# A change to a kernel

A Trainium2 kernel in raw Bass. Each change is traced through the code before it is run; then its result is given, and at the end why.

## The inputs

From the reference program:

~~~python
D_MODEL = 1024
BATCH = 1
SEQ = 1024
DEPTH = 1
HEAD_DIM = 64
BLOCK = 128
A_Q_HEADS = 6
A_KV_HEADS = 2
WINDOW = 128
A_WIDTH = A_Q_HEADS * HEAD_DIM
A_KV_WIDTH = A_KV_HEADS * HEAD_DIM
B_HEADS = 4
B_WIDTH = B_HEADS * HEAD_DIM
DECAY_RANK = 64
ICLR_RANK = 64
GATE_RANK = 128
GN_EPS = 64e-5
C_HEADS = 6
C_WIDTH = C_HEADS * HEAD_DIM
MIX_WIDTH = A_WIDTH + B_WIDTH + C_WIDTH
A_COLS = A_WIDTH + 2 * A_KV_WIDTH
B_COLS = 3 * B_WIDTH + DECAY_RANK + ICLR_RANK + GATE_RANK
C_COLS = 3 * C_WIDTH
IN_COLS = A_COLS + B_COLS + C_COLS
NUM_BUCKETS = 32
MAX_EXACT = NUM_BUCKETS // 2
MAX_DISTANCE = 128
N_EXPERTS = 16
N_GROUPS = 4
EXPERTS_PER_GROUP = N_EXPERTS // N_GROUPS
TOP_K = 2
D_FF_EXPERT = 256
LN_EPS = 1e-5
ALPHA = (2 * DEPTH) ** 0.25
BETA_INIT = (8 * DEPTH) ** -0.25
kernel_name = "hybrid_swa_rwkv7_stickbreak_grouped_moe"
_drawn_inputs = setup_inputs
def setup_inputs(seed: int = 0) -> dict:
    key = jax.random.key(seed)
    ks = iter(jax.random.split(key, 40))
    f32 = jnp.float32
    L = DEPTH
    nrm = lambda shape, s: jax.random.normal(next(ks), shape, f32) * s
    uni = lambda shape, lo, hi: jax.random.uniform(next(ks), shape, f32, lo, hi)
    return {
        "x": nrm((BATCH, SEQ, D_MODEL), 1.0),
        "ln0_g": 1.0 + nrm((D_MODEL,), 0.02),
        "ln0_b": nrm((D_MODEL,), 0.02),
        "w_in": nrm((L, D_MODEL, IN_COLS), D_MODEL ** -0.5),
        "w_out": nrm((L, MIX_WIDTH, D_MODEL), MIX_WIDTH ** -0.5 * BETA_INIT),
        "sinks": nrm((L, A_Q_HEADS), 0.5),
        "rel_bias": nrm((NUM_BUCKETS, A_Q_HEADS), 0.5),
        "shift_mu": uni((L, B_COLS), 0.0, 1.0),
        "decay_w0": uni((L, B_WIDTH), -6.0, -1.0),
        "decay_up": nrm((L, DECAY_RANK, B_WIDTH), 0.5 * DECAY_RANK ** -0.5),
        "iclr_a0": nrm((L, B_WIDTH), 0.1),
        "iclr_up": nrm((L, ICLR_RANK, B_WIDTH), ICLR_RANK ** -0.5),
        "gate_up": nrm((L, GATE_RANK, B_WIDTH), GATE_RANK ** -0.5),
        "k_k": 0.85 + nrm((L, B_WIDTH), 0.05),
        "k_a": 1.0 + nrm((L, B_WIDTH), 0.05),
        "r_k": nrm((L, B_HEADS, HEAD_DIM), 0.1),
        "lnx_g": 1.0 + nrm((L, B_WIDTH), 0.02),
        "lnx_b": nrm((L, B_WIDTH), 0.02),
        "ln1_g": 1.0 + nrm((L, D_MODEL), 0.02),
        "ln1_b": nrm((L, D_MODEL), 0.02),
        "router_w": nrm((D_MODEL, N_EXPERTS), D_MODEL ** -0.5),
        "router_bias": nrm((N_EXPERTS,), 0.01),
        "w_gate": nrm((L, N_EXPERTS, D_MODEL, D_FF_EXPERT), D_MODEL ** -0.5),
        "w_up": nrm((L, N_EXPERTS, D_MODEL, D_FF_EXPERT), D_MODEL ** -0.5),
        "w_down": nrm((L, N_EXPERTS, D_FF_EXPERT, D_MODEL), D_FF_EXPERT ** -0.5 * BETA_INIT),
        "ln2_g": 1.0 + nrm((L, D_MODEL), 0.02),
        "ln2_b": nrm((L, D_MODEL), 0.02),
    }
def setup_inputs(seed=0):
    import zlib
    import numpy as np
    out = dict(_drawn_inputs(seed))
    spreads = {}
    factors = {'sinks': 8.0,
     'decay_up': 3.05,
     'iclr_a0': 2.899,
     'lnx_g': 4.725,
     'lnx_b': 4.782,
     'ln2_g': 2.802,
     'ln2_b': 2.803}
    for name, (base, spread) in spreads.items():
        noise = np.random.default_rng([zlib.crc32(name.encode()), seed]).standard_normal(out[name].shape)
        drawn = base * np.exp(spread * noise) if base else spread * noise
        out[name] = __import__('jax').numpy.asarray(drawn.astype(out[name].dtype))
    for name, factor in factors.items():
        out[name] = (out[name] * factor).astype(out[name].dtype)
    return out
~~~

## The kernel

This version passes the check below. Parts that the changes do not touch are left out, as marked.

~~~python
from contextlib import ExitStack
import numpy as np
import concourse.bass as bass
from concourse import mybir
F32 = mybir.dt.float32
I32 = mybir.dt.int32
F32R = mybir.dt.float32r
U32 = mybir.dt.uint32
ALU = mybir.AluOpType
ACT = mybir.ActivationFunctionType
AX = mybir.AxisListType.X
P = 128
T = 1024
D = 1024
NT, ND = T // P, D // P
HALF = 512
HD = 64
# ... lines 18 to 24 left out
N_B = 8
N_CM = 18
K_TILES = (3, 4, 5, 9)
N_BUCKETS, MAX_EXACT, MAX_DISTANCE, WINDOW = 32, 16, 128, 128
N_TOEPLITZ = 384
NEG = -1e30
CLAMP = 30.0
PC = {}
# ... lines 33 to 54 left out
def bias_constants():
    dist = 255 - np.arange(N_TOEPLITZ)
# ... lines 57 to 61 left out
    hot = (np.arange(N_BUCKETS)[:, None] == bucket[None, :]) & inside[None, :]
    outside = np.broadcast_to(np.where(inside, 0.0, NEG), (N_BUCKETS, N_TOEPLITZ))
    return np.concatenate([hot, outside], axis=1)
CONST = {}
# ... lines 66 to 77 left out
N_LEVELS = 5
class Memory:
    def __init__(self, nc, start, end=229344):
        self.nc, self.at, self.end = nc, start, end
    def put(self, name, shape, dtype=F32):
        t = self.nc.alloc_sbuf_tensor_at(name, shape, dtype, offset=self.at)
        size = 4 * int(np.prod(shape[1:]))
        self.at += -(-size // 32) * 32
        assert self.at <= self.end, (name, self.at)
        return t
def bcast(ap, *dims):
    return bass.AP(ap.tensor, ap.offset, [list(ap.ap[0])] + [list(d) for d in dims])
def normalise_input(nc, ctx, x, ln_rows, w_cm, C, params, x_sb, hT, H, mem):
    sem = lambda n: ctx.enter_context(nc.semaphore(n))
# ... lines 92 to 101 left out
    const_sb, const_d, par_sb, par_d, mask_sb, mask_d = params
    with ExitStack() as inner:
        bank = [inner.enter_context(nc.psum_tensor(f"xT{d}", [P, HALF], F32)) for d in range(ND)]
        with nc.Block() as block:
            @block.sync
            def _(sp):
                for i in range(NT):
                    sp.dma_start(x_sb[:, i, :], x[i * P:(i + 1) * P, :]).then_inc(x_in[i], 16)
                for t in range(2):
                    sp.dma_start(H["w_ring"][:, t, :], w_cm[t]).then_inc(w_in[t], 16)
            @block.scalar
            def _(act):
                act.dma_start(const_sb[:], const_d).then_inc(const_in, 16)
                act.dma_start(par_sb[:], par_d).then_inc(const_in, 16)
                act.dma_start(mask_sb[:], mask_d).then_inc(const_in, 16)
                for k in range(2):
                    act.dma_start(gb[:, k, :], ln_rows[k:k + 1, :].to_broadcast([P, D])).then_inc(rows_in, 16)
                act.wait_ge(const_in, 48)
                for half in range(2):
                    i0 = 4 * half
                    act.wait_ge(aggr, i0 + 4)
                    act.activation(std[:, i0:i0 + 4], mv[:, i0:i0 + 4, 1], ACT.Sqrt, bias=LN_EPS).then_inc(std_done, 1)
                    for d in range(ND):
                        act.wait_ge(xT_done, half * ND + d + 1)
                        act.activation(hT[:, d, half * HALF:(half + 1) * HALF], bank[d][:], ACT.Identity,
                                       bias=C("ln0_b", d), scale=C("ln0_g", d)).then_inc(hT_done, 1)
            @block.vector
            def _(dve):
                for half in range(2):
                    for i in range(4 * half, 4 * half + 4):
                        dve.wait_ge(x_in[i], 16)
                        for k in range(2):
                            dve.bn_stats(stats[:, i, 6 * k:6 * k + 6],
                                         x_sb[:, i, k * HALF:(k + 1) * HALF]).then_inc(stat, 1)
                        dve.wait_ge(stat, 2 * i + 2)
                        dve.bn_aggr(mv[:, i, :], stats[:, i, :]).then_inc(aggr, 1)
                    dve.wait_ge(std_done, half + 1)
                    dve.reciprocal(rstd[:, 4 * half:4 * half + 4], std[:, 4 * half:4 * half + 4]).then_inc(rstd_done, 1)
                    dve.wait_ge(rstd_done, half + 1)
                    for i in range(4 * half, 4 * half + 4):
                        dve.tensor_scalar(x_sb[:, i, :], x_sb[:, i, :], mv[:, i, 0:1], rstd[:, i:i + 1],
                                          ALU.subtract, ALU.mult).then_inc(xn_done, 1)
            @block.tensor
            def _(pe):
                pe.wait_ge(const_in, 48)
                for half in range(2):
                    pe.wait_ge(xn_done, 4 * half + 4)
                    for d in range(ND):
                        if half:
                            pe.wait_ge(hT_done, d + 1)
                        for j in range(4):
                            mm = pe.transpose(bank[d][:, j * P:(j + 1) * P],
                                              x_sb[:, 4 * half + j, d * P:(d + 1) * P], C("ident"))
                        mm.then_inc(xT_done, 1)
PREP = ["scan", "kk", "kk2", "norm0", "norm1", "kfac", "knew", "rk", "recip", "kkn", "bonus0", "bonus1",
        "at", "rt", "ba", "bt", "kt", "pt", "bh", "kh"]
def prep_at(g, name):
    return 1 + g * len(PREP) + PREP.index(name) + 1
def project(nc, ctx, w_cm, w_v, up_d, gate_d, qk_dram, h_dram, C, hT, pm, v_tok, R, H, mem):
    sem = lambda n: ctx.enter_context(nc.semaphore(n))
# ... lines 162 to 192 left out
    with ExitStack() as inner:
        pb = [inner.enter_context(nc.psum_tensor(f"proj{b}", [P, HALF], F32)) for b in range(6)]
        sb = [inner.enter_context(nc.psum_tensor(f"small{b}", [P, HALF], F32)) for b in range(2)]
        with nc.Block() as block:
            @block.sync
            def _(sp):
                sp.dma_start(up_sb[:], up_d).then_inc(up_in, 16)
                sp.dma_start(gate_sb[:], gate_d).then_inc(up_in, 16)
                def store(u):
                    sp.wait_ge(proj_out, 2 * (N_B + u + 1))
                    sp.dma_start(qk_dram[u], stage[:, u % 2, :]).then_inc(stored[u % 2], 16)
# ... lines 204 to 223 left out
            def _(pool):
                pool.wait_ge(H["rows_in"], 32)
                for i in range(NT):
                    pool.wait_ge(H["xn_done"], i + 1)
                    if i >= 2:
                        pool.wait_ge(h_out[i % 2], 16 * (i // 2))
                    pool.tensor_tensor(hb[:, i % 2, :], x_sb[:, i, :], gb[:, 0, :], ALU.mult).then_inc(h_mul, 1)
                    pool.wait_ge(h_mul, i + 1)
                    pool.tensor_tensor(hb[:, i % 2, :], hb[:, i % 2, :], gb[:, 1, :], ALU.add).then_inc(h_done, 1)
            @block.tensor
            def _(pe):
# ... lines 235 to 260 left out
                for g in range(2):
                    cols = slice(g * P, (g + 1) * P)
                    for half in range(2):
                        hs = slice(half * HALF, (half + 1) * HALF)
                        for lhsT, rhs in ((up_sb[0:64, cols], pm[0:64, XWXA, hs]),
                                          (up_sb[64:128, cols], pm[64:128, XWXA, hs]),
                                          (gate_sb[:, cols], pm[:, XG, hs])):
# ... lines 268 to 289 left out
            def _(act):
# ... lines 291 to 318 left out
                for t in range(N_B):
                    copy_out(t)
                    if t == 2:
                        act.wait_ge(mixed, 2)
                        act.activation(pm[0:64, XWXA, :], pm[0:64, XWXA, :], ACT.Tanh).then_inc(squashed, 1)
                        act.activation(pm[:, XG, :], pm[:, XG, :], ACT.Sigmoid).then_inc(squashed, 1)
# ... lines 325 to 337 left out
                for i in range(NT):
                    act.wait_ge(v_done, i + 1)
                    act.copy(v_tok[:, i, :], pb[4 + i % 2][:]).then_inc(v_out, 1)
# ... lines 341 to 348 left out
            def _(dve):
# ... lines 350 to 356 left out
                for t in range(N_B):
# ... lines 358 to 361 left out
                    dve.scalar_tensor_tensor(pm[:, t, :], diff[:], C("mu", t), praw[:, 1:T + 1],
# ... lines 363 to 365 left out
                for g in range(2):
                    r, k, v = (pm[:, (R0, K0, V0)[j] if g == 0 else (R1, K1, V1)[j], :] for j in range(3))
# ... lines 368 to 404 left out
                    dve.tensor_tensor(k, k, Pinv[:, 0:T], ALU.mult).then_inc(prep, 1)
                    dve.tensor_copy(PT[:, g, :], Pe[:, :, CH]).then_inc(prep, 1)
                    dve.wait_ge(v_done, NT)
                    after("pt")
                    dve.tensor_tensor(per_chunk(bh[:, g, :]), per_chunk(bt[:, g, :]), at_PT, ALU.mult).then_inc(prep, 1)
                    dve.tensor_tensor(per_chunk(kh[:, g, :]), per_chunk(k), at_PT, ALU.mult).then_inc(prep, 1)
TURNS = [x for level in range(1, N_LEVELS + 1) for x in (f"T{level}", f"Y{level}", f"X{level}")][:-1]
MADE = ["turn", "A0", "A1", "A2", "A3", "AV", "X0", *TURNS, "GU", "RT", "MT"]
KEPT_ACT = ["a_tok", "bh_tok", "X0", *[x for x in TURNS if x[0] != "Y"], "GU"]
KEPT_DVE = ["kh_tok", "v_tok", "A0", "A1", "A2", "A3", "level0", "XT0", "AV",
# ... lines 415 to 421 stand in the diff
    bh_tok = R["bh_tok"]
    kh_tok = R["kh_tok"]
    v_tok = mem.put("vb_tok", [P, NT, 256])
    Am = mem.put("chunk_products", [P, 2, 4, 512])
    XT = mem.put("inverse_T", [P, 2, 4, P])
    X = mem.put("inverse", [P, 2, 4, P])
    Tm = mem.put("inverse_step", [P, 2, 4, P])
    GU = mem.put("gu", [P, 2, 2, 4, HD])
    RT, S = R["RT"], R["S"]
    MT = mem.put("state_map", [P, 2, 4, P])
    made = [sem("made0"), sem("made1")]
    kept_act = [sem("kept_act0"), sem("kept_act1")]
    kept_dve = [sem("kept_dve0"), sem("kept_dve1")]
    z_done, s_done, y_done, y_out = sem("z_done"), sem("s_done"), sem("y_done"), sem("y_out")
    def cols4(ap):
        return ap.rearrange("p (h t) -> p h t", h=4)
    def part(st, hh, kind, ar):
        at = kind * 256 + ar * P
        return Am[:, st, hh, at:at + P]
    with ExitStack() as inner:
# ... lines 442 to 447 stand in the diff
                    n = i // 2
                    B = bank[3 * st:3 * st + 3]
                    act_has = lambda x: pe.wait_ge(kept_act[st], upto(KEPT_ACT, n, x))
                    dve_has = lambda x: pe.wait_ge(kept_dve[st], upto(KEPT_DVE, n, x))
                    ts = slice(i * P, (i + 1) * P)
                    if name == "turn":
                        if n:
                            pe.wait_ge(kept_dve[st], n * len(KEPT_DVE))
                        for g in range(2):
                            pe.transpose(B[0][:, g * P:(g + 1) * P], AR[:, g, i, 0, :], C("ident"))
                            pe.transpose(B[0][:, (2 + g) * P:(3 + g) * P], bh[:, g, ts], C("ident"))
                            pe.transpose(B[1][:, g * P:(g + 1) * P], kh[:, g, ts], C("ident"))
                            mm = pe.transpose(B[1][:, (2 + g) * P:(3 + g) * P], pm[:, (V0, V1)[g], ts], C("ident"))
                    elif name[0] == "A" and name != "AV":
# ... lines 462 to 465 left out
                        elif hh == 1:
                            dve_has("v_tok")
# ... lines 468 to 471 left out
                        pe.matmul(dst[:, 0:256], pm[e * HD:(e + 1) * HD, (K0, K1)[g], ts], ar, start=True, stop=True)
                        mm = pe.matmul(dst[:, 256:512], bt[e * HD:(e + 1) * HD, g, ts], ar, start=True, stop=True)
                    elif name == "AV":
                        dve_has("A3")
                        for hh in range(4):
                            mm = pe.matmul(B[1][:, hh * HD:(hh + 1) * HD], part(st, hh, 0, 0),
                                           v_tok[:, i, hh * HD:(hh + 1) * HD], start=True, stop=True)
# ... lines 479 to 512 left out
                def outputs_and_state(st, i):
# ... lines 514 to 517 left out
                    for g in range(2):
                        for e in range(2):
# ... lines 520 to 523 left out
                            mm = pe.matmul(dst, v_tok[:, i, hh * HD:(hh + 1) * HD], part(st, hh, 0, 1),
                                           start=False, stop=i == 0, skip_group_check=True)
                    pe.wait_ge(kept_dve[st], upto(KEPT_DVE, n, "MT3"))
                    for cc in range(2):
# ... lines 528 to 539 left out
                        for g in range(2):
# ... lines 541 to 543 left out
                            mm = pe.matmul(dst, kh_tok[rows, i, g * P:(g + 1) * P], v_tok[rows, i, g * P:(g + 1) * P],
# ... lines 545 to 556 left out
            def _(act):
# ... lines 558 to 573 left out
                for i in range(0, NT, 2):
# ... lines 575 to 577 left out
                    for st in range(2):
                        act.wait_ge(y_done, i + st + 1)
                        cols = slice((i + st) * P, (i + st + 1) * P)
                        for g in range(2):
                            ins = act.copy(mixT[:, 3 + g, cols], ybank[:, g * P:(g + 1) * P])
                        ins.then_inc(y_out, 1)
            @block.vector
            def _(dve):
                def step(name, st, i):
# ... lines 587 to 594 left out
                    elif name == "v_tok":
                        dve.tensor_copy(v_tok[:, i, :], B[1][:, 256:512]).then_inc(done, 1)
# ... lines 597 to 614 left out
                    elif name[0] == "Y":
                        was_made(name)
                        level = int(name[1]) - 1
                        dve.copy_predicated(XT[:, st, :, :], bcast(masks[:, level * P:(level + 1) * P], [0, 4], [1, P]),
# ... lines 619 to 626 left out
                        cc, g = q // 2, q % 2
                        dve.scalar_tensor_tensor(MT[:, st, q, :], C("ident"), PT[:, g, 2 * i + cc:2 * i + cc + 1],
                                                 B[cc][:, g * P:(g + 1) * P], ALU.mult, ALU.add).then_inc(done, 1)
                for i in range(0, NT, 2):
                    for name in KEPT_DVE:
                        for st in range(2):
                            step(name, st, i + st)
                    for c in range(2 * i, min(2 * i + 4, NCH - 1)):
                        dve.wait_ge(z_done, c + 1)
                        dve.tensor_tensor(S[:, (c + 1) % 2, :, :], zbank[:, 0:256].rearrange("p (g v) -> p g v", g=2),
# ... lines 637 to 646 stand in the diff
    w = mem.put("weights", [P, ring, HALF])
    acc = mem.put("later_softplus", [P, 3, HALF])
    late_end = mem.at
    zeros = mem.put("zeros", [P, P])
    qa = mem.put("window_qk", [P, 4, T])
    rel = mem.put("rel_bias", [32, 8])
    hot = mem.put("bucket_one_hot", [32, 2, N_TOEPLITZ])
    toep = mem.put("toeplitz_rows", [8, N_TOEPLITZ])
    bias = mem.put("bias", [P, 6, 256])
    sink = mem.put("sink", [P, 8])
    late = Memory(nc, start, late_end)
    L = late.put("logits", [P, 2, 6, 256])
    Pr = late.put("probs", [P, 2, 6, 256])
    PrT = late.put("probs_T", [P, 2, 12, P])
    st = late.put("softmax_stats", [P, 2, 6, 8])
# ... lines 662 to 668 stand in the diff
    RAW, MASKED = -1, 0
    sp_at = lambda u, step: 2 * (u + 1) + step
    acc_done, s_done, w_raw, w_done, av_done, o_out = (sem(f"sb_{n}") for n in ("acc", "s", "w_raw", "w", "av", "o"))
    zero_done, toep_made, toep_kept, toep_out, bias_in = (sem(n) for n in ("zero_done", "toep_made", "toep_kept", "toep_out", "bias_in"))
    l_made, l_kept, stat, stat2, p_done, p_norm, pT_made, pT_kept, o_made, o_kept = (
        sem(f"win_{n}") for n in ("l_made", "l_kept", "stat", "stat2", "p", "p_norm", "pT_made", "pT_kept", "o_made", "o_kept"))
    groups = [(h, qg) for h in range(6) for qg in range(2)]
    diag = [kb >= 4 * qg for _, qg, kb in UNITS]
    first = [kb == 4 * qg + 3 for _, qg, kb in UNITS]
    last = [kb == 0 for _, _, kb in UNITS]
# ... lines 679 to 685 left out
    def norm_part(v):
        g, half = v // 2, v % 2
        hs = slice(half * HALF, (half + 1) * HALF)
        return g, hs, mixT[:, 3 + g, hs]
    NZ = 5
    with ExitStack() as inner:
        gb = inner.enter_context(nc.psum_tensor("norm_bank", [P, HALF], F32))
        zb = [inner.enter_context(nc.psum_tensor(f"z{b}", [P, HALF], F32)) for b in range(NZ)]
        ob = [inner.enter_context(nc.psum_tensor(f"o{b}", [P, HALF], F32)) for b in range(2)]
        tb = zb[NZ - 1]
# ... lines 696 to 710 stand in the diff
                        sp_.wait_ge(toep_kept, 1)
                        sp_.dma_start(toep_dram, toep[0:6, :].unsqueeze(1).to_broadcast([6, P, N_TOEPLITZ])).then_inc(toep_out, 16)
# ... lines 713 to 722 stand in the diff
                    pe.wait_ge(qk_in[t % 2], 32 * (t // 2 + 1))
                    if u >= NZ:
                        pe.wait_ge(w_raw, u - NZ + 1)
                    elif u == NZ - 1:
                        pe.wait_ge(toep_kept, 1)
                    pe.matmul(zb[u % NZ][:, c0[u]:], qk[rows, t % 2, 1, kb * P:(kb + 1) * P],
                              qk[rows, t % 2, 0, qg * HALF + c0[u]:(qg + 1) * HALF],
                              start=True, stop=True).then_inc(z_done, 1)
                def suffix(u):
                    pe.wait_ge(sp_step, sp_at(u, MASKED))
# ... lines 733 to 740 left out
                def values(u):
# ... lines 742 to 745 left out
                        pe.wait_ge(o_out, g - 1)
                    rows = slice((h % 2) * HD, (h % 2 + 1) * HD)
                    pe.matmul(ob[g % 2][rows, c0[u]:], v_tok[:, kb, h * HD:(h + 1) * HD], w[:, u % ring, c0[u]:],
                              start=first[u], stop=last[u], skip_group_check=True).then_inc(av_done, 1)
                def norm(lag, v):
                    if lag == 0:
                        pe.matmul(gb[:], C("head_mean"), norm_part(v)[2], start=True, stop=True).then_inc(mean_done, 1)
                    elif lag == 2:
                        pe.wait_ge(squared, v + 1)
                        pe.wait_ge(centred, v + 1)
# ... lines 756 to 761 stand in the diff
                    if u + 2 < N:
                        scores(u + 2)
                    if u and u - 1 < N:
                        suffix(u - 1)
                    if u >= 2:
                        values(u - 2)
            @block.scalar
            def _(act):
                def weights(u):
                    act.wait_ge(s_done, u + 1)
# ... lines 772 to 790 left out
                        norm(*norm_at[u])
                    if u < N:
                        act.wait_ge(z_done, u + 1)
                        if u >= ring:
                            act.wait_ge(sp_step, sp_at(u - ring, RAW))
                        b = ex[:, u % ring, c0[u]:]
                        act.activation(b, zb[u % NZ][:, c0[u]:], ACT.Exp).then_inc(e_done, 1)
                        act.wait_ge(e_done, u + 1)
                        act.activation(b, b, ACT.Ln, bias=1.0).then_inc(l_done, 1)
                    if u >= 2:
                        weights(u - 2)
# ... lines 802 to 811 stand in the diff
                        if v:
                            dve.wait_ge(gn_done, v)
                        dve.tensor_tensor(yc[:], norm_part(v)[2], gb[:], ALU.subtract).then_inc(centred, 1)
                    if u < N:
                        dve.wait_ge(l_done, u + 1)
                        if u >= ring:
                            dve.wait_ge(s_done, u - ring + 1)
                            dve.wait_ge(acc_done, 2 * adds[u - ring])
                        d = slice(c0[u], c0[u] + P)
                        dve.scalar_tensor_tensor(sp[:, u % ring, c0[u]:], ex[:, u % ring, c0[u]:], CLAMP,
                                                 zb[u % NZ][:, c0[u]:], ALU.min, ALU.max).then_inc(sp_step, 1)
# ... lines 823 to 829 left out
                    if u >= 2:
                        v = u - 2
                        dve.wait_ge(w_raw, v + 1)
                        if diag[v]:
                            dve.copy_predicated(w[:, v % ring, c0[v]:c0[v] + P], masks[:, N_LEVELS * P:(N_LEVELS + 1) * P],
# ... lines 835 to 837 left out
                        if last[v]:
# ... lines 839 to 842 left out
                            dve.tensor_copy(mixT[rows, 5 + h // 2, qg * HALF:(qg + 1) * HALF], ob[g % 2][rows, :]
# ... lines 844 to 874 left out
    with ExitStack() as inner:
        lb = inner.enter_context(nc.psum_tensor("logit_banks", [P, 4 * HALF], F32))
        pTb = inner.enter_context(nc.psum_tensor("prob_banks", [P, 3 * HALF], F32))
        ob = inner.enter_context(nc.psum_tensor("out_bank", [P, HALF], F32))
        blocks = lambda n: (1,) if n == 0 else (0, 1)
        keys = [slice(P, 256) if n == 0 else slice(0, 256) for n in range(NT)]
        with nc.Block() as block:
            @block.tensor
            def _(pe):
                pe.wait_ge(qa_in, 64)
                def logits(n):
# ... lines 886 to 888 left out
                    for e in range(2):
                        rows = slice(e * HD, (e + 1) * HD)
                        for j in range(3):
                            at = e * 2 * HALF + j * 256
                            mm = pe.matmul(lb[:, at + lo:at + 256], qa[rows, j, n * P:(n + 1) * P],
# ... lines 894 to 904 left out
                def outputs(n):
# ... lines 906 to 908 left out
                    for h in range(6):
                        e, j = h // 3, h % 3
                        for kb in blocks(n):
                            mm = pe.matmul(ob[e * HD:(e + 1) * HD, j * P:(j + 1) * P],
                                           v_tok[:, n - 1 + kb, 384 + e * HD:384 + (e + 1) * HD], PrT[:, n % 2, 2 * h + kb, :],
# ... lines 914 to 925 left out
            def _(act):
                def exponentials(n):
                    b = n % 2
                    act.wait_ge(stat, 4 * (n + 1))
                    if n >= 2:
                        act.wait_ge(pT_made, n - 1)
                    for h in range(6):
                        act.activation(Pr[:, b, h, keys[n]], L[:, b, h, keys[n]], ACT.Exp, bias=st[:, b, 1, h:h + 1],
                                       accum_out=st[:, b, 2, h:h + 1])
                    act.activation(st[:, b, 3, 0:6], st[:, b, 3, 0:6], ACT.Exp).then_inc(p_done, 1)
                exponentials(0)
                for n in range(NT):
                    if n + 1 < NT:
                        exponentials(n + 1)
                    act.wait_ge(pT_made, n + 1)
                    if n >= 2:
                        act.wait_ge(o_made, n - 1)
                    if n == 0:
                        act.copy(PrT[:, 0, :, :].rearrange("p (h k) q -> p h k q", k=2)[:, :, 1, :],
                                 pTb[:].rearrange("p (h k q) -> p h k q", h=6, k=2)[:, :, 1, :]).then_inc(pT_kept, 1)
                    else:
                        act.copy(PrT[:, n % 2, :, :].rearrange("p a q -> p (a q)"), pTb[:]).then_inc(pT_kept, 1)
            @block.vector
            def _(dve):
# ... lines 950 to 977 left out
                dve.wait_ge(rel_in, 48)
                logits(0)
                for n in range(NT + 1):
# ... lines 981 to 984 left out
                    if n:
                        dve.wait_ge(o_made, n)
                        dve.tensor_copy(mixT[:, 0:3, (n - 1) * P:n * P],
                                        ob[:, 0:3 * P].rearrange("p (j q) -> p j q", j=3)).then_inc(o_kept, 1)
N_EXPERTS, N_GROUPS, PER_GROUP, TOP_K, FF = 16, 4, 4, 2, 256
MAX_BLOCKS = TOP_K * T // P + N_EXPERTS - 1 + 1
MIN_BLOCKS = TOP_K * T // P
PLAN_ENDS = MAX_BLOCKS + 1
PLAN = PLAN_ENDS + N_EXPERTS
EXPERTS_AT = 108672
W_COLS = 2 * ND * FF + 2 * D
N_WBUF = 3
SPARE_ROW = TOP_K * T
SLOT_BLOCKS = MAX_BLOCKS + 1
# ... lines 999 to 1014 left out
def mix_and_route(nc, ctx, wgu_d, wd_d, h_dram, h1_dram, rows4, rw_d, rb_d, route_d, C, mixT, w_out, w_out_in, K, mem):
    sem = lambda n: ctx.enter_context(nc.semaphore(n))
    h1, rows, gates, slots, plan = K["h1"], K["rows"], K["gates"], K["slots"], K["plan"]
    hb_at = mem.at
    hb = mem.put("h_in", [P, 2, D])
    r_at = mem.at
    r = mem.put("residual", [P, 2, D])
# ... lines 1022 to 1032 left out
    at_place = nc.alloc_sbuf_tensor_at("at_place", [P, TOP_K * NT, P], F32, offset=hb_at)
    in_block = nc.alloc_sbuf_tensor_at("in_block", [P, TOP_K * NT, SLOT_BLOCKS], F32, offset=r_at)
    block_ids = nc.alloc_sbuf_tensor_at("block_ids", [P, TOP_K * NT, SLOT_BLOCKS, 2], F32,
                                        offset=r_at + 4 * TOP_K * NT * SLOT_BLOCKS)
# ... lines 1037 to 1054 left out
    with ExitStack() as inner:
        mb = [inner.enter_context(nc.psum_tensor(f"m{b}", [P, HALF], F32)) for b in range(4)]
        xb = [inner.enter_context(nc.psum_tensor(f"rx{b}", [P, HALF], F32)) for b in range(2)]
        rbk = inner.enter_context(nc.psum_tensor("router_bank", [P, HALF], F32))
        cb = inner.enter_context(nc.psum_tensor("count_bank", [P, HALF], F32))
        with nc.Block() as block:
            @block.sync
            def _(sp):
                for k in range(4):
                    sp.dma_start(rows[:, k, :], rows4[k:k + 1, :].to_broadcast([P, D])).then_inc(par_in, 16)
                sp.dma_start(rw[:].rearrange("p k e -> p (k e)"), rw_d).then_inc(par_in, 16)
                sp.dma_start(rb[:], rb_d.to_broadcast([P, 16])).then_inc(par_in, 16)
                sp.dma_start(rc[:], route_d.to_broadcast([P, N_ROUTE])).then_inc(par_in, 16)
                for i in range(NT):
                    if i >= 2:
                        sp.wait_ge(resid, 2 * (i - 1))
                    sp.dma_start(hb[:, i % 2, :], h_dram[i * P:(i + 1) * P, :]).then_inc(h_in[i % 2], 16)
                    if i >= 2:
                        sp.wait_ge(h1_done, i - 1)
                        sp.dma_start(h1_dram[(i - 2) * P:(i - 1) * P, :], h1[:, i - 2, :]).then_inc(h1_out, 16)
                for i in range(NT - 2, NT):
                    sp.wait_ge(h1_done, i + 1)
                    sp.dma_start(h1_dram[i * P:(i + 1) * P, :], h1[:, i, :]).then_inc(h1_out, 16)
                for e in range(2):
                    load_expert(sp, e, K, wgu_d, wd_d)
                sp.wait_ge(h1_out, 16 * NT)
            @block.tensor
            def _(pe):
                def mix(i, between=None):
                    for half in range(2):
# ... lines 1085 to 1089 left out
                        for k in range(ND):
                            mm = pe.matmul(mb[n % 4][:], mixT[:, k, i * P:(i + 1) * P],
                                           w_out[:, k, half * HALF:(half + 1) * HALF], start=k == 0, stop=k == ND - 1)
# ... lines 1093 to 1105 left out
                pe.wait_ge(w_out_in, 16)
# ... lines 1107 to 1125 left out
            def _(act):
                for i in range(NT):
                    act.wait_ge(ln_aggr, i + 1)
                    act.activation(std[:, i, 0:1], mv[:, i, 1:2], ACT.Sqrt, bias=LN_EPS).then_inc(ln_std, 1)
                    act.wait_ge(xT_made, i + 1)
                    if i:
                        act.wait_ge(r_made, i)
                    for d in range(ND):
                        act.activation(xT[:, d, :], xb[d // 4][:, (d % 4) * P:(d % 4 + 1) * P], ACT.Identity,
                                       bias=C("ln1_b", d), scale=C("ln1_g", d)).then_inc(xT_kept, 1)
                act.wait_ge(r_made, NT)
                act.activation(score[:].rearrange("p i e -> p (i e)"), rbk[:, 0:P], ACT.Sigmoid).then_inc(scored, 1)
            @block.gpsimd
            def _(pool):
                for k in range(TOP_K):
                    pool.iota(ids[:, k, :, 0], pattern=[[P, NT]], base=0, channel_multiplier=1).then_inc(ids_done, 1)
                    pool.iota(ids[:, k, :, 1], pattern=[[P, NT]], base=k * T - SPARE_ROW, channel_multiplier=1).then_inc(ids_done, 1)
                pool.wait_ge(par_in, 16 * 7)
                for i in range(NT):
                    pool.wait_ge(xn, i + 1)
                    pool.tensor_tensor(h1[:, i, :], r[:, i % 2, :], rows[:, 0, :], ALU.mult).then_inc(h1_mul, 1)
                    pool.wait_ge(h1_mul, i + 1)
                    pool.tensor_tensor(h1[:, i, :], h1[:, i, :], rows[:, 1, :], ALU.add).then_inc(h1_done, 1)
# ... lines 1149 to 1321 left out
def load_expert(eng, e, K, wgu_d, wd_d):
# ... lines 1323 to 1325 left out
    eng.dma_start(K["experts"][:, w, n:n + 2 * D], wd_d[e, :, :]).then_inc(K["experts_in"][w], 16)
def experts(nc, ctx, h1_dram, y_dram, wgu_d, wd_d, out, C, K, mem):
    sem = lambda n: ctx.enter_context(nc.semaphore(n))
# ... lines 1329 to 1331 left out
    WD = W[:, :, 2 * ND * FF:2 * ND * FF + 2 * D].rearrange("p w (k f) -> p w k f", k=2)
# ... lines 1333 to 1337 left out
    xg = mem.put("slot_rows", [P, 2, D])
# ... lines 1339 to 1342 left out
    y = mem.put("slot_out", [P, 2, D])
# ... lines 1344 to 1355 left out
    with ExitStack() as inner:
        gub = inner.enter_context(nc.psum_tensor("gu_bank", [P, HALF], F32))
        xb = [inner.enter_context(nc.psum_tensor(f"xg_bank{b}", [P, HALF], F32)) for b in range(2)]
        ab = inner.enter_context(nc.psum_tensor("act_bank", [P, HALF], F32))
        yb = [inner.enter_context(nc.psum_tensor(f"y_bank{b}", [P, HALF], F32)) for b in range(4)]
        with nc.Block() as block:
            @block.sync
            def _(sp):
                load = lambda e: load_expert(sp, e, K, wgu_d, wd_d)
                def signal(e):
                    sp.wait_ge(w_in[weight_buffer(e)], 32 * (e // N_WBUF + 1))
                    sp.nop().then_inc(w_ready, 1)
                load(2)
                signal(0)
                for e in range(N_WBUF, N_EXPERTS):
                    signal(e - N_WBUF + 1)
                    at = PLAN_ENDS + e - N_WBUF
                    sp.wait_ge(stored, sp.value_load(plan[0:1, at:at + 1], min_val=0, max_val=MAX_BLOCKS) + 1)
                    load(e)
                for e in range(N_EXPERTS - N_WBUF + 1, N_EXPERTS):
                    signal(e)
# ... lines 1377 to 1550 left out
def combine(nc, ctx, y_dram, out, K, mem):
    sem = lambda n: ctx.enter_context(nc.semaphore(n))
    h1, rows, gates = K["h1"], K["rows"], K["gates"]
    R = 3
    yg = mem.put("y_rows", [P, R, TOP_K, D])
    f = mem.put("sum", [P, R, D])
    o = mem.put("normed", [P, R, D])
# ... lines 1558 to 1567 left out
        def _(sp):
            def load(i):
                if i >= R:
                    sp.wait_ge(y2_done, i - R + 1)
                for k in range(TOP_K):
                    sp.dma_start(yg[:, i % R, k, :], y_dram[k * T + i * P:k * T + (i + 1) * P, :]
                                 ).then_inc(y_in[i % R], 16)
            for i in range(R):
                load(i)
            for i in range(NT):
                if i + R < NT:
                    load(i + R)
                sp.wait_ge(bias_pool, i + 1)
                sp.wait_ge(bias_dve, i + 1)
                sp.dma_start(out[i * P:(i + 1) * P, :], o[:, i % R, :]).then_inc(o_out[i % R], 16)
            for b in range(R):
                sp.wait_ge(o_out[b], 16 * len(range(b, NT, R)))
        @block.scalar
        def _(act):
            def first(i):
                act.wait_ge(y_in[i % R], 32 * (i // R + 1))
                if i >= R:
                    act.wait_ge(xn, i - R + 1)
                act.activation(f[:, i % R, :], yg[:, i % R, 0, :], ACT.Copy, scale=gates[:, 0, i:i + 1]).then_inc(y1_done, 1)
            first(0)
            for i in range(NT):
                if i + 1 < NT:
                    first(i + 1)
                act.wait_ge(aggr, i + 1)
                act.activation(std[:, i, 0:1], mv[:, i, 1:2], ACT.Sqrt, bias=LN_EPS).then_inc(dev, 1)
                act.wait_ge(shift, i + 1)
                if i >= R:
                    act.wait_ge(o_out[i % R], 16 * (i // R))
                act.activation(o[:, i % R, :], f[:, i % R, :], ACT.Identity, bias=std[:, i, 2:3],
                               scale=std[:, i, 1:2]).then_inc(xn, 1)
        @block.gpsimd
        def _(pool):
            for i in range(NT):
                b = i % R
                pool.wait_ge(xn, i + 1)
                pool.tensor_tensor(o[:, b, :], o[:, b, :], rows[:, 2, :], ALU.mult).then_inc(gain, 1)
                pool.wait_ge(gain, i + 1)
                pool.tensor_tensor(o[:, b, HALF:], o[:, b, HALF:], rows[:, 3, HALF:], ALU.add).then_inc(bias_pool, 1)
        @block.vector
        def _(dve):
            def add_bias(i):
                dve.wait_ge(gain, i + 1)
                dve.tensor_tensor(o[:, i % R, 0:HALF], o[:, i % R, 0:HALF], rows[:, 3, 0:HALF], ALU.add).then_inc(bias_dve, 1)
            for i in range(NT):
                b = i % R
                dve.wait_ge(y1_done, i + 1)
                dve.scalar_tensor_tensor(f[:, b, :], yg[:, b, 1, :], gates[:, 1, i:i + 1], f[:, b, :],
                                         ALU.mult, ALU.add).then_inc(y2_done, 1)
                dve.wait_ge(y2_done, i + 1)
                dve.scalar_tensor_tensor(f[:, b, :], h1[:, i, :], ALPHA, f[:, b, :], ALU.mult, ALU.add).then_inc(f_done, 1)
                dve.wait_ge(f_done, i + 1)
                for k in range(2):
                    dve.bn_stats(stats[:, i, 6 * k:6 * k + 6], f[:, b, k * HALF:(k + 1) * HALF]).then_inc(stat, 1)
                dve.wait_ge(stat, 2 * i + 2)
                dve.bn_aggr(mv[:, i, :], stats[:, i, :]).then_inc(aggr, 1)
                if i >= 2:
                    add_bias(i - 2)
                dve.wait_ge(dev, i + 1)
                dve.reciprocal(std[:, i, 1:2], std[:, i, 0:1]).then_inc(inv, 1)
                dve.wait_ge(inv, i + 1)
                dve.scalar_tensor_tensor(std[:, i, 2:3], mv[:, i, 0:1], -1.0, std[:, i, 1:2],
                                         ALU.mult, ALU.mult).then_inc(shift, 1)
            add_bias(NT - 2)
            add_bias(NT - 1)
def hybrid_decoder(nc, d, out, dbg=None, stop=None):
    h_dram = nc.dram_tensor("h_scratch", [T, D], F32).ap()
    toep_dram = nc.dram_tensor("toeplitz_scratch", [6, P, N_TOEPLITZ], F32).ap()
    h1_dram = nc.dram_tensor("h1_scratch", [T, D], F32).ap()
    y_dram = nc.dram_tensor("y_scratch", [SPARE_ROW + 1, D], F32).ap()
    qk_dram = nc.dram_tensor("qk_scratch", [N_CM - N_B, P, T], F32).ap()
    with ExitStack() as ctx:
        keep = Memory(nc, 17408)
        const_sb = keep.put("const_sb", [P, N_CONST])
        par_sb = keep.put("par_sb", [P, N_PC])
        mask_sb = keep.put("mask_sb", [P, (N_LEVELS + 1) * P], I32)
        def C(name, k=0, n=None):
            if name in CONST:
                at, width = CONST[name]
                return const_sb[:, at:at + width]
            at = PC[name][0] + k
            return par_sb[:, at:at + (n or 1)]
        early = keep.at
        v_tok = keep.put("v_tok", [P, NT, HALF])
        spent = keep.at
        pm = keep.put("mixed_channels", [P, N_B, T])
        R = {"AR": keep.put("ar", [P, 2, NT, 2, P]), "bt": keep.put("bt", [P, 2, T])}
        wv_at = keep.at
        R["bh"], R["kh"] = keep.put("bh", [P, 2, T]), keep.put("kh", [P, 2, T])
        R["wv"] = nc.alloc_sbuf_tensor_at("wv_sb", [P, ND, HALF], F32, offset=wv_at)
        gate_at = keep.at
        R["g"], R["bonus"] = keep.put("gate", [P, 2, T]), keep.put("bonus", [P, 2, T])
        R["PT"] = keep.put("chunk_decay", [P, 2, NCH])
        zone = keep.at
        hT = keep.put("hT", [P, ND, T])
        mixT = nc.alloc_sbuf_tensor_at("mixT", [P, ND, T], F32, offset=zone)
        work = keep.at
        for name, tile in (("bh_tok", 0), ("kh_tok", 5)):
            R[name] = nc.alloc_sbuf_tensor_at(name, [P, NT, 256], F32, offset=zone + tile * 4 * T)
        R["RT"] = nc.alloc_sbuf_tensor_at("r_total", [P, 2, 2, P], F32, offset=zone + 2 * 4 * T)
# ... lines 1672 to 1677 stand in the diff
             "gb": nc.alloc_sbuf_tensor_at("ln0_rows", [P, 2, D], F32, offset=ar_at + 8 * D)}
        for name in ("xn_done", "rows_in"):
            H[name] = ctx.enter_context(nc.semaphore(name))
        H["w_in"] = [ctx.enter_context(nc.semaphore(f"w_in{b}")) for b in range(2)]
        after_ring = work + 8 * ND * P
        late = Memory(nc, early, zone)
        K = {"h1": late.put("h1", [P, NT, D]), "rows": late.put("ln_rows", [P, 4, D]),
             "gates": late.put("gates", [P, 2, NT]), "slots": late.put("slots", [P, 2, NT], I32),
             "plan": late.put("plan", [1, PLAN], I32), "ids": late.put("slot_ids", [P, SLOT_BLOCKS, 2], I32)}
        first = EXPERTS_AT
        step = (work + 4 * ND * D - first) // 8 * 4
        assert late.at < first and first + 4 * W_COLS <= zone and first + 2 * step + 4 * W_COLS <= 229344
        K["experts"] = bass.AP(nc.alloc_sbuf_tensor_at("expert_weights", [P, (2 * step) // 4 + W_COLS], F32, offset=first), 0,
                               [[(2 * step) // 4 + W_COLS, P], [step // 4, N_WBUF], [1, W_COLS]])
        K["experts_in"] = [ctx.enter_context(nc.semaphore(f"expert_in{b}")) for b in range(N_WBUF)]
        stages = {
            "normalise": lambda: normalise_input(
                nc, ctx, d["x"], d["ln_rows"], d["w_cm"], C,
# ... lines 1696 to 1704 stand in the diff
            "experts": lambda: experts(nc, ctx, h1_dram, y_dram, d["w_gate_up"], d["w_down"], out, C, K,
                                       Memory(nc, late.at, first)),
            "combine": lambda: combine(nc, ctx, y_dram, out, K, Memory(nc, late.at)),
        }
        for name, stage in stages.items():
            stage()
            if stop == name:
                break
        if dbg is not None:
            dbg(nc, ctx, dict(hT=hT, pm=pm, ob=mixT[:, 3:5, :], v_tok=v_tok, mixT=mixT, par_sb=par_sb, h_dram=h_dram, qk_dram=qk_dram, h1_dram=h1_dram, **R, **K), out)
def lay_out(v):
# ... lines 1716 to 1723 left out
    for g in range(2):
        for kind in range(3):
            at = 256 * kind + P * g
            b_tiles.append(w[:, b0 + at:b0 + at + P])
            mus.append(mu[at:at + P])
# ... lines 1729 to 1733 left out
    o = v["w_out"][0]
    w_out = np.concatenate([o[HD * (j + 3 * e):HD * (j + 3 * e + 1)] for j in range(3) for e in range(2)] + [o[384:]])
# ... lines 1736 to 1740 left out
    return {
# ... lines 1742 to 1744 left out
        "masks": np.ascontiguousarray(level_masks()),
# ... lines 1746 to 1749 left out
        "w_out": f(w_out.reshape(ND, P, D).transpose(1, 0, 2).reshape(P, ND * D)),
        "w_gate_up": f(np.concatenate([v["w_gate"][0], v["w_up"][0]], axis=2).reshape(N_EXPERTS, ND, P, 2 * FF)
                       .transpose(0, 2, 1, 3).reshape(N_EXPERTS, P, ND * 2 * FF)),
        "w_down": f(v["w_down"][0].reshape(N_EXPERTS, 2, P, D).transpose(0, 2, 1, 3).reshape(N_EXPERTS, P, 2 * D)),
# ... lines 1754 to 1761 left out
def kernel(**inputs):
# ... lines 1763 to 1768 left out
    out = nc.dram_tensor("result", (T, D), F32, kind="ExternalOutput").ap()
    hybrid_decoder(nc, d, out)
    done = run_bass_kernel_spmd(nc, [arrays], core_ids=[0])
    return done.results[0]["result"].reshape(1, T, D)
~~~

## The check

Each version is built for the chip and then run in the instruction-level simulator with its race detector on. The run must end, and the outputs must be finite and agree with the reference within bounds. A version can fail by a data race, a semaphore race, a deadlock, NaN or inf, wrong values, a read of memory that it has not written, or a refusal by the build. The simulator fills memory that was never written with NaN and refuses most reads of bytes that still belong to an earlier tile. The race detector takes semaphore waits and drains, with what follows from them, as order. Queue order serves between TensorE's matmuls and transposes, except in the row-tile case below; on another engine it does not order a compute instruction's write after an earlier compute instruction's read, whatever the distance. It also counts as data races, when nothing orders them, two engines on one PSUM bank and 32-partition quadrant, reads included; two matmuls from different row tiles of one tiling mode into one bank and quadrant; and two Pool instructions in which different Q7 cores both read or both write the same 16 partitions, the cores being counted from each operand's start partition. A wait on an engine's compute instruction covers its earlier compute instructions. Most reads of SBUF or PSUM bytes last written under another tensor's name are refused, padding included.

## Change 1, to the kernel above

~~~diff
--- before.py
+++ after.py
@@ -415,7 +415,7 @@
             *[x for x in TURNS if x[0] == "Y"], "RT", "MT0", "MT1", "MT2", "MT3"]
 def upto(steps, n, name):
     return n * len(steps) + steps.index(name) + 1
-def rwkv(nc, ctx, C, masks, pm, R, mixT, mem):
+def rwkv(nc, ctx, qk_dram, qk, qk_in, C, masks, pm, R, mixT, mem):
     sem = lambda n: ctx.enter_context(nc.semaphore(n))
     AR, bt, bh, kh, gT, PT, bonus = (R[n] for n in ("AR", "bt", "bh", "kh", "g", "PT", "bonus"))
     XR = mem.put("x_rhs", [P, NT, 4, 2, HD])
@@ -442,6 +442,10 @@
         bank = [inner.enter_context(nc.psum_tensor(f"rw{b}", [P, HALF], F32)) for b in range(8)]
         ybank, zbank = bank[6], bank[7]
         with nc.Block() as block:
+            @block.sync
+            def _(sp):
+                for k in range(2):
+                    sp.dma_start(qk[:, 0, k, :], qk_dram[3 * k]).then_inc(qk_in[0], 16)
             @block.tensor
             def _(pe):
                 def step(name, st, i):
@@ -637,10 +641,10 @@
                                           bcast(C("head_ones"), [0, 2], [1, P]), ALU.mult).then_inc(s_done, 1)
 UNITS = [(h, qg, kb) for h in range(6) for qg in range(2) for kb in range(4 * qg + 3, -1, -1)]
 GN_FIRST, GN_EVERY, GN_LAGS = 6, 12, 8
-def attend(nc, ctx, w_out_d, w_out, w_out_in, qk_dram, toep_dram, rel_d, hot_d, sinks_d, C, masks, v_tok, mixT, R, mem, upper):
+def attend(nc, ctx, w_out_d, w_out, w_out_in, qk_dram, toep_dram, rel_d, hot_d, sinks_d, C, masks, v_tok, mixT, R, qk, qk_in, mem, upper):
     sem = lambda n: ctx.enter_context(nc.semaphore(n))
     start = mem.at
-    qk = mem.put("qk", [P, 2, 2, T])
+    mem.at += 4 * 4 * T
     ring = 4
     ex = upper.put("exp_z", [P, ring, HALF])
     sp = mem.put("softplus", [P, ring, HALF])
@@ -662,7 +666,6 @@
     yc, y2 = mem.put("y_centred", [P, HALF]), mem.put("y_squared", [P, HALF])
     mean_done, centred, squared, var_done, log_var, gn_rstd, gn_scaled, gn_gain, gn_bonus, gn_done = (
         sem(f"gn_{n}") for n in ("mean", "centred", "squared", "var", "log_var", "rstd", "scaled", "gain", "bonus", "done"))
-    qk_in = [sem("qk_in0"), sem("qk_in1")]
     qa_in, rel_in = sem("qa_in"), sem("rel_in")
     z_done, e_done, l_done = (sem(f"sb_{n}") for n in ("z", "exp", "log"))
     sp_step = sem("sb_softplus")
@@ -696,15 +699,15 @@
         with nc.Block() as block:
             @block.sync
             def _(sp_):
-                sp_.dma_start(w_out[:].rearrange("p k d -> p (k d)"), w_out_d).then_inc(w_out_in, 16)
                 sp_.dma_start(rel[:, 0:6], rel_d).then_inc(rel_in, 16)
                 sp_.dma_start(hot[:].rearrange("p a m -> p (a m)"), hot_d).then_inc(rel_in, 16)
                 sp_.dma_start(sink[:, 0:6], sinks_d.to_broadcast([P, 6])).then_inc(rel_in, 16)
                 for t in range(3):
                     if t == 2:
                         sp_.wait_ge(av_done, 24)
-                    sp_.dma_start(qk[:, t % 2, 0, :], qk_dram[t]).then_inc(qk_in[t % 2], 16)
-                    sp_.dma_start(qk[:, t % 2, 1, :], qk_dram[3 + t]).then_inc(qk_in[t % 2], 16)
+                    if t:
+                        sp_.dma_start(qk[:, t % 2, 0, :], qk_dram[t]).then_inc(qk_in[t % 2], 16)
+                        sp_.dma_start(qk[:, t % 2, 1, :], qk_dram[3 + t]).then_inc(qk_in[t % 2], 16)
                     if t == 1:
                         for k in range(4):
                             sp_.dma_start(qa[:, k, :], qk_dram[6 + k]).then_inc(qa_in, 16)
@@ -713,10 +716,9 @@
                         sp_.wait_ge(toep_out, 16)
                         sp_.dma_start(bias[:], bass.AP(toep_dram.tensor, 127, [[N_TOEPLITZ - 1, P], [P * N_TOEPLITZ, 6], [1, 256]])
                                       ).then_inc(bias_in, 16)
+                        sp_.dma_start(w_out[:].rearrange("p k d -> p (k d)"), w_out_d).then_inc(w_out_in, 16)
             @block.tensor
             def _(pe):
-                pe.wait_ge(rel_in, 48)
-                pe.matmul(tb[0:6, 0:N_TOEPLITZ], rel[:, 0:6], hot[:, 0, :], start=True, stop=True).then_inc(toep_made, 1)
                 def scores(u):
                     h, qg, kb = UNITS[u]
                     rows, t = slice((h % 2) * HD, (h % 2 + 1) * HD), h // 2
@@ -756,6 +758,8 @@
                         pe.matmul(gb[:], C("head_mean"), y2[:], start=True, stop=True).then_inc(var_done, 1)
                 scores(0)
                 scores(1)
+                pe.wait_ge(rel_in, 48)
+                pe.matmul(tb[0:6, 0:N_TOEPLITZ], rel[:, 0:6], hot[:, 0, :], start=True, stop=True).then_inc(toep_made, 1)
                 for u in range(N + 2):
                     if u in norm_at:
                         norm(*norm_at[u])
@@ -802,10 +806,11 @@
             @block.vector
             def _(dve):
                 dve.memset(zeros[:], 0.0).then_inc(zero_done, 1)
-                dve.wait_ge(toep_made, 1)
-                dve.tensor_tensor(toep[0:6, :], tb[0:6, 0:N_TOEPLITZ], hot[0:6, 1, :], ALU.add).then_inc(toep_kept, 1)
                 dve.wait_ge(zero_done, 1)
                 for u in range(N + 2):
+                    if u == 1:
+                        dve.wait_ge(toep_made, 1)
+                        dve.tensor_tensor(toep[0:6, :], tb[0:6, 0:N_TOEPLITZ], hot[0:6, 1, :], ALU.add).then_inc(toep_kept, 1)
                     if norm_at.get(u, (1, 0))[0] == 0:
                         v = norm_at[u][1]
                         dve.wait_ge(mean_done, v + 1)
@@ -1672,6 +1677,8 @@
         R["S"] = nc.alloc_sbuf_tensor_at("state", [P, 2, 2, P], F32, offset=zone + 2 * 4 * T + 4 * 512)
         w_out = nc.alloc_sbuf_tensor_at("w_out", [P, ND, D], F32, offset=work)
         w_out_in = ctx.enter_context(nc.semaphore("w_out_in"))
+        qk = nc.alloc_sbuf_tensor_at("qk_ahead", [P, 2, 2, T], F32, offset=spent)
+        qk_in = [ctx.enter_context(nc.semaphore(f"qk_in{b}")) for b in range(2)]
         ar_at = spent + 4 * N_B * T
         H = {"x_sb": pm, "w_ring": nc.alloc_sbuf_tensor_at("w_ring", [P, 2, ND * P], F32, offset=work),
              "hb": nc.alloc_sbuf_tensor_at("h_rows", [P, 2, D], F32, offset=ar_at),
@@ -1696,9 +1703,9 @@
                 (const_sb, d["consts"], par_sb, d["params"], mask_sb, d["masks"]), pm, hT, H, Memory(nc, after_ring)),
             "project": lambda: project(nc, ctx, d["w_cm"], d["w_v"], d["up"], d["gate_up"], qk_dram, h_dram, C, hT,
                                        pm, v_tok, R, H, Memory(nc, after_ring)),
-            "rwkv": lambda: rwkv(nc, ctx, C, mask_sb, pm, R, mixT, Memory(nc, work)),
+            "rwkv": lambda: rwkv(nc, ctx, qk_dram, qk, qk_in, C, mask_sb, pm, R, mixT, Memory(nc, work)),
             "attend": lambda: attend(nc, ctx, d["w_out"], w_out, w_out_in, qk_dram, toep_dram, d["rel_bias"], d["bucket_hot"], d["sinks"], C, mask_sb,
-                                     v_tok, mixT, R, Memory(nc, spent, gate_at), Memory(nc, work + 4 * ND * D)),
+                                     v_tok, mixT, R, qk, qk_in, Memory(nc, spent, gate_at), Memory(nc, work + 4 * ND * D)),
             "route": lambda: mix_and_route(nc, ctx, d["w_gate_up"], d["w_down"], h_dram, h1_dram, d["ln_rows"][2:6, :], d["router_w"],
                                            d["router_bias"], d["route"], C, mixT, w_out, w_out_in, K,
                                            Memory(nc, late.at, first)),
~~~

### Trace

1. The hunks, in order.
- `rwkv` gains the arguments `qk_dram, qk, qk_in`.
- `rwkv` gains a sync queue: two DMAs `qk[:, 0, k, :] <- qk_dram[3 * k]`, each adding 16 to `qk_in[0]`.
- `attend` takes `qk, qk_in`; `mem.put("qk", ...)` becomes `mem.at += 4 * 4 * T`.
- The local `qk_in` semaphores of `attend` go.
- The `w_out` load leaves the head of the sync queue; the `qk` loads for `t == 0` go.
- The `w_out` load returns after the `bias` load; the Toeplitz matmul into `tb` and its `rel_in` wait leave the head of the PE queue.
- That wait and matmul return after `scores(0)` and `scores(1)`.
- The DVE `toep` add and its `toep_made` wait move into trip `u == 1`.
- `qk_ahead` `[P, 2, 2, T]` is placed at `offset=spent`; `qk_in` is created at the top.
- The two stage calls pass the new names.

2. Where does `qk_ahead` lie? `spent = keep.at` is taken just before `pm = keep.put("mixed_channels", [P, N_B, T])`, so `pm` starts at `spent`. One `pm` tile is 4 × 1024 = 4096 bytes, and `pm` spans 8 × 4096 = 32768 bytes. `qk_ahead` spans 2 × 2 × 4096 = 16384 bytes, which is `pm` tiles 0 to 3. The old `qk` sat at the same address, `Memory(nc, spent, gate_at)`, but was first written in `attend`, after the `rwkv` block.

3. What do the new DMAs write, and when? For k = 0, `qk[:, 0, 0, :]` is bytes `spent` + 0 to 4095, which is `pm[:, 0, :]`, from `qk_dram[0]`. For k = 1, `qk[:, 0, 1, :]` is bytes 4096 to 8191, which is `pm[:, 1, :]`, from `qk_dram[3]`. The queue holds no `wait_ge`, so both issue as soon as the `rwkv` block opens. Nothing in `rwkv` waits on `qk_in[0]`. Any access of `pm` tile 0 or 1 inside `rwkv` is therefore unordered against a DMA write under another name.

4. Which `pm` tiles does `rwkv` read? The printed reads are `pm[:, (V0, V1)[g], ts]` in the "turn" transposes and `pm[e * HD:(e + 1) * HD, (K0, K1)[g], ts]` in the product matmuls, for i = 0 up to 7. The values of `R0, K0, V0, R1, K1, V1, XWXA, XG` stand in lines left out. Eight names fill eight tiles, four of them read here; the question is which two names own tiles 0 and 1.

5. `lay_out` appends B tiles as `for g`, `for kind in range(3)`: r0, k0, v0, r1, k1, v1. Taken alone as the head of the list, that makes tile 1 equal to K0, which step 4 shows is read by `rwkv`. That would be a conflict.

6. That reading is tested against `project`, and it disagrees with the passing code. The ACT queue runs `if t == 2: act.wait_ge(mixed, 2)` and then applies `Tanh` to `pm[0:64, XWXA, :]` and `Sigmoid` to `pm[:, XG, :]` in place. The DVE loop writes `pm[:, t, :]` for `t in range(N_B)` in order. The activations must see both tiles already mixed, and the wait value is 2 at trip t = 2, when `copy_out` has produced only tiles 0, 1 and 2. The increment of `mixed` is in a line left out, but a tile with index above 2 has not been copied out on this same ACT queue at that point, so it cannot have been mixed. So `XWXA` and `XG` lie among tiles 0 to 2, and a count of 2 over a loop in tile order selects tiles 0 and 1. Step 5 is corrected: the loop in `lay_out` appends after two earlier entries, and r0, k0, v0, r1, k1, v1 take tiles 2 to 7.

7. Are tiles 0 and 1 dead in `rwkv`? Their last printed readers are the low-rank matmuls in `project`: `pm[0:64, XWXA, hs]`, `pm[64:128, XWXA, hs]`, `pm[:, XG, hs]`. Their results reach `rwkv` through `AR`, `bt`, `bh`, `kh`, `PT` and the K tiles of `pm`. K0, V0, K1, V1 are tiles 3, 4, 6, 7, from byte 12288 up, clear of bytes 0 to 8191. Slot 1 of `qk` (tiles 2 and 3, including K0) is written only in `attend`, at t = 1, as before.

8. Order across the block edge. The low-rank matmuls feed the DVE preparation, and `qk_dram[0]` and `qk_dram[3]` are written by `store(u)` on the sync queue in `project` with `stored[u % 2]`. The new DMAs follow one block edge later rather than two. The closing waits of `project`'s sync queue and the wait before the PT steps are in lines left out. The printed `rwkv` PE queue opens "turn" at n = 0 with no wait on `project`'s DVE results, so the block edge orders the engines; the printed lines show no unordered access here, though DMA completion of the stores is not visible.

9. Counts on `qk_in`. `scores` waits `qk_in[t % 2] >= 32 * (t // 2 + 1)`. At t = 0 the wait is `qk_in[0] >= 32`, met by exactly the two DMAs from `rwkv`. At t = 1, `qk_in[1] >= 32` from two DMAs in `attend`. At t = 2, `qk_in[0] >= 64`, after `av_done >= 24`, which lies behind the PE wait at 32. Only full totals are awaited. Sources match the old ones: `qk_dram[0]` and `qk_dram[3 + 0]`. All reads and writes use the name `qk_ahead`.

10. Layout in `attend`. `mem.at += 16384` equals the old padded size, so `sp` starts at the same offset. `late` starts at `start` and is first written in the second block, after the last `scores`.

11. The `tb` bank. `tb = zb[4]`. PE order is `scores(0)`, `scores(1)`, Toeplitz matmul, then `scores(2)` at u = 0, `scores(3)` at u = 1, `scores(4)` at u = 2, which waits `toep_kept >= 1` before writing `zb[4]`. DVE adds at u = 1 after `toep_made >= 1`. DVE trip 0 needs `l_done >= 1`, from `z_done >= 1`, from `scores(0)`. PE at u = 1 runs `suffix(0)`, needing only DVE trip 0. No cycle forms. Row tiles: unit 1 uses rows 0 to 63 into `zb[1]`, a different bank from `zb[4]`, and DVE's read of `hot` is covered through `toep_made` behind `rel_in >= 48`.

12. `rel_in` was the PE's first wait; `scores(0)` and `scores(1)` read only `qk` and need `qk_in` alone. The sync queue at t = 1 blocks on `toep_kept` and `toep_out`, both reached early, then reaches `av_done >= 24`.

13. `w_out`. The load sits under `if t == 1`, so it issues once and adds 16; `mix_and_route` waits `w_out_in >= 16`. It overwrites `rwkv` scratch at `work`, later than before, and `upper` starts above it at `work + 32768`.

14. Weighing. The riskiest new access is the unwaited DMA into `pm` tiles 0 and 1 during `rwkv`. It is closed by `if t == 2: act.wait_ge(mixed, 2)`, which places `XWXA` and `XG` in those tiles, both finished in `project`. The remaining doubt is the unprinted tile indices and the store completion of step 8, either of which would show as a race. The forecast is a pass.

Verdict before the run: it passes the check (chance of passing: 80 in 100).

### Result

The version passed the check.

## Why change 1 passed

A near version read memory that it had not written, or went out of bounds:

~~~text
RuntimeError: Attempt to read data for sbuf tensor qk_2893 (id: 61) accessed memory that's potentially conflicting with
  - qk_ahead_69 (line 1680, 
~~~

From that version to this one:

~~~diff
--- before.py
+++ after.py
@@ -642,8 +642,8 @@
 UNITS = [(h, qg, kb) for h in range(6) for qg in range(2) for kb in range(4 * qg + 3, -1, -1)]
 GN_FIRST, GN_EVERY, GN_LAGS = 6, 12, 8
-def attend(nc, ctx, w_out_d, w_out, w_out_in, qk_dram, toep_dram, rel_d, hot_d, sinks_d, C, masks, v_tok, mixT, R, qk_in, mem, upper):
+def attend(nc, ctx, w_out_d, w_out, w_out_in, qk_dram, toep_dram, rel_d, hot_d, sinks_d, C, masks, v_tok, mixT, R, qk, qk_in, mem, upper):
     sem = lambda n: ctx.enter_context(nc.semaphore(n))
     start = mem.at
-    qk = mem.put("qk", [P, 2, 2, T])
+    mem.at += 4 * 4 * T
     ring = 4
     ex = upper.put("exp_z", [P, ring, HALF])
@@ -1706,5 +1706,5 @@
             "rwkv": lambda: rwkv(nc, ctx, qk_dram, qk, qk_in, C, mask_sb, pm, R, mixT, Memory(nc, work)),
             "attend": lambda: attend(nc, ctx, d["w_out"], w_out, w_out_in, qk_dram, toep_dram, d["rel_bias"], d["bucket_hot"], d["sinks"], C, mask_sb,
-                                     v_tok, mixT, R, qk_in, Memory(nc, spent, gate_at), Memory(nc, work + 4 * ND * D)),
+                                     v_tok, mixT, R, qk, qk_in, Memory(nc, spent, gate_at), Memory(nc, work + 4 * ND * D)),
             "route": lambda: mix_and_route(nc, ctx, d["w_gate_up"], d["w_down"], h_dram, h1_dram, d["ln_rows"][2:6, :], d["router_w"],
                                            d["router_bias"], d["route"], C, mixT, w_out, w_out_in, K,
~~~

The first `qk` slot is now filled one block early and read one block later, so writer and reader must use one tensor name. The check's rule decides the case: most reads of bytes last written under another tensor's name are refused, and the near version's read was.

The DMAs in `rwkv` write `qk[:, 0, k, :]`, 2 × 4096 = 8192 bytes from `spent`, under `qk_ahead`. The line `mem.at += 4 * 4 * T` reserves the same 16384 bytes without creating a tensor, and the stage call hands `qk` to `attend`, so `scores(0)` reads under `qk_ahead` behind `qk_in[0] >= 32`.

The near version kept `qk = mem.put("qk", [P, 2, 2, T])` in `attend`. `Memory(nc, spent, gate_at)` puts it on the same bytes, and no load fills slot 0 under that name before `scores(0)`, since `if t:` skips t = 0. The message names this pair: a read of `qk_2893` conflicting with `qk_ahead_69`. The reading instruction is not named; it is likely the first `scores` matmul. In the original kernel the `mem.put` line was safe because `attend` itself loaded t = 0 under that name.

The other risk, the unwaited DMAs landing on `pm` tiles 0 and 1 during `rwkv`, raised no race. A chip run was not made.

The trace in hindsight. Step 5's reading of tile 1 as K0 was false: the pass rules it out, since `rwkv` reads K0 with no order against the new DMAs. Step 9 decided the near version's fault with "All reads and writes use the name `qk_ahead`", and step 6 decided the overlap with `pm`, withdrawing step 5's reading of tile 1 as K0. Steps 6 and 7 rested on inference: the tile indices and the increment of `mixed` are left out. Step 8 rested on the unprinted closing waits of `project`. The run settles both doubts for the checker: no race on `pm` tiles 0 and 1, and none on `qk_dram[0]` or `qk_dram[3]`. The exact indices in step 7 (3, 4, 6, 7) remain unconfirmed.

To carry over. When a load is moved into an earlier stage, check that the later stage reads through the same tensor object that the load wrote, not a second allocation at the same offset, and that the earlier stage no longer touches the bytes being overwritten.
